# A change to a kernel

A Trainium2 kernel in Tile. Each change is traced through the code before it is run; then its result is given, and at the end why.

## The inputs

From the reference program:

~~~python
D_MODEL = 1024
BATCH = 1
SEQ = 512
DEPTH = 2
HEAD_DIM = 64
A_GROUPS = 4
A_WIDTH = A_GROUPS * HEAD_DIM
A_CHUNK = 128
B_HEADS = 4
B_WIDTH = B_HEADS * HEAD_DIM
RET_CHUNK = 128
ROPE_BASE = 10000.0
C_HEADS = 8
C_KV_HEADS = 2
C_WIDTH = C_HEADS * HEAD_DIM
C_KV_WIDTH = C_KV_HEADS * HEAD_DIM
CMP_BLOCK = 32
CMP_STRIDE = 16
SEL_BLOCK = 64
N_SEL = 8
WINDOW = 512
Q_BLOCK = 128
D_MIX = A_WIDTH + B_WIDTH + C_WIDTH
IN_COLS = 2 * A_WIDTH + 4 * B_WIDTH + C_WIDTH + 6 * C_KV_WIDTH + 3 * C_HEADS
D_FF = 2816
CONV_WIDTH = 3
DN_ALPHA = (2 * DEPTH) ** 0.25
DN_BETA = (8 * DEPTH) ** -0.25
LN_EPS = 1e-5
NEG = -1e30
BIG = 1e30
kernel_name = 'hymba_style_gmlp_retnet_nsa_deepnorm_block'
_first_inputs = setup_inputs
_narrow_inputs = setup_inputs
~~~

The reference program's inputs, by name, type and shape:

~~~text
x: float32 [1, 512, 1024]
c: float32 [1, 1024]
w_ada: float32 [2, 1024, 6144]
b_ada: float32 [2, 6144]
w_in: float32 [2, 1024, 2840]
a_ln_g: float32 [2, 4, 64]
a_ln_b: float32 [2, 4, 64]
a_ws: float32 [2, 4, 128, 128]
a_bs: float32 [2, 4, 128]
b_gn_g: float32 [2, 4, 64]
b_gn_b: float32 [2, 4, 64]
c_pos_k: float32 [2, 32, 64]
c_w1_k: float32 [2, 2048, 64]
c_w2_k: float32 [2, 64, 64]
c_pos_v: float32 [2, 32, 64]
c_w1_v: float32 [2, 2048, 64]
c_w2_v: float32 [2, 64, 64]
w_out: float32 [2, 1024, 1024]
ln1_g: float32 [2, 1024]
ln1_b: float32 [2, 1024]
w_up: float32 [2, 1024, 5632]
conv_w: float32 [2, 3, 5632]
conv_b: float32 [2, 5632]
w_down: float32 [2, 2816, 1024]
ln2_g: float32 [2, 1024]
ln2_b: float32 [2, 1024]
~~~

## The kernel

This version passes the check below. Parts that the changes do not touch are left out, as marked.

~~~python
import math
from contextlib import ExitStack
import numpy as np
import concourse.bass as bass
import concourse.tile as tile
from concourse import mybir
from concourse._compat import with_exitstack
F32 = mybir.dt.float32
F32R = mybir.dt.float32r
BF16 = mybir.dt.bfloat16
AF = mybir.ActivationFunctionType
OP = mybir.AluOpType
AX = mybir.AxisListType
P = 128
S = 512
D = 1024
NT = S // P
KD = D // P
L = 2
HD = 64
IN_COLS = 2840
DFF = 2816
NFF = DFF // P
# ... lines 24 to 28 left out
C_ZA, C_QB, C_KB, C_VB, C_GB = 0, 512, 768, 1024, 1280
# ... lines 30 to 40 left out
def _tables():
# ... lines 42 to 47 left out
    half = HD // 2
# ... lines 49 to 70 left out
class Weights:
    AHEAD = 2
# ... lines 73 to 76 left out
        self.raw = {}
        self.parts = {}
        self.slots = {}
# ... lines 80 to 82 left out
        t = self.pool.tile([P, 1024], F32, tag="wraw", name="wraw", bufs=3)
        for view, src in self.jobs[i][2]:
            self.nc.sync.dma_start(view(t), src)
        self.raw[i] = t
    def split(self, i):
        if i >= len(self.jobs) or i in self.parts:
            return
        key, n, srcs = self.jobs[i]
# ... lines 91 to 95 left out
        if key in self.slots:
            hi, lo = self.slots[key]()
        else:
            hi = self.pool.tile([P, 1024], F32R, tag="whi", name="whi", bufs=3)
# ... lines 100 to 103 left out
        for j, f in enumerate(views):
            src = t[:, :512].rearrange("p (a r n) -> p r a n", r=4, a=2) if len(views) > j + 1 else f(t)
            self.nc.scalar.copy(f(hi), src)
            eng = self.nc.gpsimd if key[0] in self.on_pool else self.nc.vector
            eng.tensor_tensor(f(lo), src, f(hi).bitcast(F32), op=OP.subtract)
        self.parts[i] = (hi, lo)
    def next(self, key, ahead=AHEAD, loads=3):
        i = self.i
        assert self.jobs[i][0] == key, (self.jobs[i][0], key)
        self.i += 1
        self.split(i)
        r = self.parts.pop(i)
        self.parts[i] = None
        raw = r.__class__ is not tuple
        for j in range(i + 1, i + 1 + ahead):
            if j < len(self.jobs) and self.jobs[j][1] != "raw":
                for j2 in range(i + 1, j):
                    self.load(j2)
                self.split(j)
        for j in range(i + 1, i + 1 + loads - raw):
            self.load(j)
        return r
@with_exitstack
def tile_trunk(ctx, tc, I, tab, out, layers=L):
    nc = tc.nc
    V, A, G, T = nc.vector, nc.scalar, nc.gpsimd, nc.tensor
    const = ctx.enter_context(tc.tile_pool(name="const", bufs=1))
    wpool = ctx.enter_context(tc.tile_pool(name="w", bufs=2))
    pool = ctx.enter_context(tc.tile_pool(name="sb", bufs=1))
# ... lines 133 to 137 left out
    def m4(name):
        return pool.tile([P, 1024], F32, tag="m4", name=name, bufs=5)
# ... lines 140 to 142 left out
        return pool.tile([P, 512], dt, tag="p", name="pt", bufs=PB)
    def hA(name, dt=F32R):
        return pool.tile([P, 4, 512], dt, tag="hA", name=name, bufs=4)
    def hB(name, dt=F32R):
        return pool.tile([P, 4, 512], dt, tag="hB", name=name, bufs=4)
    def h4(name, dt=F32R):
        return pool.tile([P, 2, 512], dt, tag="h4", name=name, bufs=1)
# ... lines 150 to 156 stand in the diff
    def job_cols(key, l, parts, k0=0, k1=KD):
        tot = sum(w for _, w in parts)
        kk = k1 - k0
        srcs = []
        off = 0
        for c0, w in parts:
            srcs.append((lambda t, off=off, w=w, tot=tot, kk=kk:
                         t[:, :kk * tot].rearrange("p (k n) -> p k n", k=kk)[:, :, off:off + w],
                         in_src(l, c0, w)[:, k0:k1, :]))
            off += w
        jobs.append((key, kk * tot, srcs))
    ADA_RUNS = {0: (0, D), 1: (3 * D, 4 * D), 2: (2 * D, 5 * D)}
    WO_EARLY = 1
    WO_ORDER = ([(cc, h) for h in range(2) for cc in range(WO_EARLY)] +
                [(cc, h) for cc in range(WO_EARLY, 4) for h in range(2)])
    ADA_AT = [n for n in range(4, 60) if n % 8 != 7]
    def ada_jobs(l, bank):
        wa = I["w_ada"][l].rearrange("(p k) n -> p k n", k=KD)
        return [(("ada", l, bank, k, h), "raw", [(lambda t: t[:, :D], wa[:, k, c0:c0 + D])])
                for k in range(KD) for h, c0 in enumerate(ADA_RUNS[bank])] + [None, None]
    def job_tm(key, l, parts):
        for h in range(2):
            job_cols(key + (h,), l, parts, 4 * h, 4 * h + 4)
    def job_rows(key, ap, r0, ncol, c0, nr):
        srcs = [(lambda t: t[:, :nr * ncol].rearrange("p (k n) -> p k n", k=nr),
                 ap[r0:r0 + nr * P, c0:c0 + ncol].rearrange("(k p) n -> p k n", p=P))]
        jobs.append((key, nr * ncol, srcs))
    VGK = ((0, 3), (3, 6), (6, 8))
    for l in range(layers):
        if l == 0:
            for k in range(KD):
                rowk = I["w_in"][0][k * P:(k + 1) * P, :]
                jobs.append((("s", k), 768, [(lambda t: t[:, :768], rowk[:, C_QC:C_QC + 768])]))
# ... lines 190 to 194 left out
        job_tm(("za0", l), l, [(C_ZA, 256)])
        job_tm(("za1", l), l, [(C_ZA + 256, 256)])
        for k0, k1 in VGK:
            job_cols(("vg", l, k0), l, [(C_VSL, 128), (C_VWN, 152)], k0, k1)
        for b, c0 in enumerate((C_KSL, C_KWN)):
            job_cols(("k", l, b), l, [(c0, P)])
# ... lines 201 to 207 stand in the diff
                j = aj.pop(0)
                if j:
                    jobs.append(j)
        jobs.extend(j for j in aj if j)
        for cc, h in WO_ORDER:
            job_rows(("wo", l, cc, h), I["w_out"][l], 512 * h, 256, cc * 256, 4)
        wu = I["w_up"][l]
        for ct in range(NFF):
            for b in range(2):
                job_rows(("up", l, ct, b), wu, 0, P, b * DFF + ct * P, KD)
        for kk in range(NFF):
            job_rows(("dn", l, kk), I["w_down"][l], kk * P, D, 0, 1)
    ws = Weights(nc, wpool, jobs)
    cin = const.tile([P, KD], F32, name="cin")
    nc.sync.dma_start(cin, I["c"].rearrange("b (p k) -> p (b k)", k=KD))
    ce = const.tile([P, KD], F32, name="ce")
    A.activation(ce, cin, AF.Exp, scale=-1.0)
    V.tensor_scalar(ce, ce, 1.0, None, op0=OP.add)
    V.reciprocal(ce, ce)
    V.tensor_tensor(ce, ce, cin, op=OP.mult)
# ... lines 228 to 231 left out
    ident = tabv("ident")
    cs = tabv("cs").rearrange("p (c s f) -> p c s f", c=NT, s=2)
    nc.sync.dma_start(ident, tab[:, :P])
    identb = const.tile([P, P], BF16, name="identb")
    cmaskb = const.tile([P, P], BF16, name="cmaskb")
# ... lines 237 to 249 left out
    XA = const.tile([P, NT, D], F32, name="xa")
    X = [XA[:, t, :] for t in range(NT)]
    def bcast_row(dst, src):
        load(dst, src[None, :].to_broadcast([P, src.shape[0]]))
    def ada_bank(l, bank):
        pm = ps()
        bt = ada_bias(l, bank)
        for k in range(KD):
            for h in range(2):
                raw = ws.next(("ada", l, bank, k, h))
                for a2 in range(2):
                    a = 2 * h + a2
                    T.matmul(pm[32 * a:32 * a + 32, :], ce[:, k:k + 1].to_broadcast([P, 32]), raw[:, a2 * 512:(a2 + 1) * 512],
                             start=(k == 0), stop=(k == KD - 1), tile_position=(0, 32 * a))
                yield
        yield from ada_finish(l, bank, pm, bt)
    def ada_dve(l, bank):
        accs = []
        bt = ada_bias(l, bank)
        for c0 in ADA_RUNS[bank]:
            acc = m4("acc")
            accs.append(acc)
            for k in range(KD):
# ... lines 273 to 279 stand in the diff
        pm = ps()
        for a in range(4):
            T.matmul(pm[32 * a:32 * a + 32, :], ones, accs[a // 2][:, (a % 2) * 512:(a % 2 + 1) * 512],
                     start=True, stop=True, tile_position=(0, 32 * a))
        yield
        yield from ada_finish(l, bank, pm, bt)
    def ada_bias(l, bank):
        bt = pool.tile([P, 512], F32, tag="adab", name="adab", bufs=1)
        for a in range(4):
            c0 = ADA_RUNS[bank][a // 2] + 512 * (a % 2)
            nc.gpsimd.dma_start(bt[32 * a:32 * a + 32, :], I["b_ada"][l][None, c0:c0 + 512].to_broadcast([32, 512]))
        return bt
    def ada_finish(l, bank, pm, bt):
        ms = pool.tile([P, 512], F32, tag="modg", name="modg", bufs=1) if bank == 2 else bt
        V.tensor_tensor(ms, pm, bt, op=OP.add)
        res = ms
        yield
        if bank != 2:
            pc = ps()
            for j in range(4):
                T.transpose(pc[:, j * P:(j + 1) * P], ms[:, j * P:(j + 1) * P], ident)
# ... lines 301 to 308 left out
    LAST = 4
# ... lines 310 to 312 left out
        for bank in range(3):
            yield from ada_dve(l, bank)
    def run(g):
        for _ in g:
            pass
    def params(l):
        rows = t2()[:68, :P]
        for j, nm in enumerate(("ln1_g", "ln1_b", "ln2_g", "ln2_b")):
            nc.sync.dma_start(rows[8 * j:8 * j + 8, :], I[nm][l].rearrange("(k p) -> k p", p=P))
        for j, nm in enumerate(("c_pos_k", "c_pos_v")):
            nc.sync.dma_start(rows[32 + 16 * j:48 + 16 * j, :],
                              I[nm][l].rearrange("(m a) d -> m (a d)", a=2))
# ... lines 325 to 328 left out
        pp = ps()
        T.transpose(pp[:, 0:68], rows, ident[:68, :68])
        for j in range(4):
            T.transpose(pp[:, 68 + 44 * j:112 + 44 * j], cw[:, j, :], ident[:44, :44])
        cols = pool.tile([P, 244], F32, tag="pcol", name="pcol", bufs=1)
        V.tensor_copy(cols, pp[:, :244])
# ... lines 335 to 337 left out
    def affine(mc, g=None, b=None):
        ab = pool.tile([P, 2, KD], F32, tag="ab", name="ab", bufs=1)
        if g is None:
            V.tensor_copy(ab[:, 0, :], mc[:, 1, :])
            V.tensor_copy(ab[:, 1, :], mc[:, 0, :])
        else:
            V.tensor_tensor(ab[:, 0, :], mc[:, 1, :], g, op=OP.mult)
# ... lines 345 to 356 stand in the diff
                o, i = h32[:, j * P:(j + 1) * P], pb[:, j * P:(j + 1) * P]
# ... lines 358 to 369 stand in the diff
        return h[k // 4][:, k % 4, :]
    def htok(h, k, t0, t1):
        j = k % 4
        v = h[k // 4].rearrange("p j n -> p (j n)").rearrange("p (t j n) -> p t j n", t=NT, n=P)
        return v[:, t0, j, :] if t1 == t0 + 1 else v[:, t0:t1, j, :]
    def norm64(x, gt, bt_, eng):
        xg = x.rearrange("p (n d) -> p n d", d=HD)
        ng = 8
        st = pool.tile([P, 4, ng], F32, tag="nst", name="nst", bufs=2)
        V.reduce_sum(st[:, 0, :], xg, axis=AX.X)
        V.tensor_scalar(st[:, 1, :], st[:, 0, :], -1.0 / HD, None, op0=OP.mult)
        V.tensor_tensor(xg, xg, st[:, 1, :, None].to_broadcast([P, ng, HD]), op=OP.add)
        sq = t2()
        A.activation(sq, x, AF.Square)
        V.reduce_sum(st[:, 2, :], sq.rearrange("p (n d) -> p n d", d=HD), axis=AX.X)
        V.tensor_scalar(st[:, 2, :], st[:, 2, :], 1.0 / HD, EPS, op0=OP.mult, op1=OP.add)
        G.tensor_tensor(st[:, 3, :], st[:, 2, :], mhalf[:, :ng], op=OP.pow)
        V.tensor_tensor(xg, xg, st[:, 3, :, None].to_broadcast([P, ng, HD]), op=OP.mult)
        xn = x.rearrange("p (n f) -> p n f", f=256)
        eng.tensor_tensor(xn, xn, gt[:, None, :].to_broadcast([P, 2, 256]), op=OP.mult)
        eng.tensor_tensor(xn, xn, bt_[:, None, :].to_broadcast([P, 2, 256]), op=OP.add)
    def compress_load(l):
        w1 = []
        for nm in ("c_w1_k", "c_w1_v"):
# ... lines 394 to 401 left out
    def compress_in(pk, pos):
        F = big("F")[:, :1024].rearrange("p (h g n m) -> p h g n m", h=2, g=2, n=32)
        for h in range(2):
            for g in range(2):
                for a in range(2):
                    src = pk[64 * g:64 * g + 64, :].rearrange("p (n m a) -> p a n m", n=32, a=2)[:, a]
                    V.tensor_tensor(F[64 * a:64 * a + 64, h, g], src,
                                    pos[64 * a:64 * a + 64, None, 8 * h:8 * h + 8].to_broadcast([64, 32, 8]),
                                    op=OP.add)
        return F
    def compress_mm(Fs, w1):
        pc = ps()
        for m in range(16):
            h = m // 8
            for j in range(2):
                T.matmul(pc[64 * j:64 * j + 64, :62], w1[j][:, m, :], Fs[j][:, h, :, h:h + 31, m % 8],
                         start=(m == 0), stop=(m == 15), tile_position=(0, 64 * j))
        return pc
    for l in range(layers):
        if l == 0:
            hh = [hA("hh0"), hA("hh1")]
            hl = [hA("hl0"), hA("hl1")]
        else:
# ... lines 425 to 438 stand in the diff
            for k in range(k0, k1):
                a, b = hx(hh, k, t, t + 1), hx(hl, k, t, t + 1)
                T.matmul(o, a, wh[:, k - k0, :], start=(first and k == 0), stop=False)
                T.matmul(o, a, wl[:, k - k0, :], start=False, stop=False)
                T.matmul(o, b, wh[:, k - k0, :], start=False, stop=(last and k == KD - 1))
        def tm_all(key, done):
            wts = []
            for tp in range(2):
                bank = ps()
                for h in range(2):
                    if not tp:
                        wts.append(ws.next(key + (h,)))
                    for s_ in range(2):
                        tm(wts[h], bank[:, s_ * 256:(s_ + 1) * 256], 2 * tp + s_, 256, 4 * h, 4 * h + 4,
                           s_ == 0, s_ == 1)
                        if h and s_:
                            done(tp, bank)
                        yield
        Q = [hB("q0"), hB("q1")] if l else None
        def put_q(r, pq):
            qa, qb = Q[0][:, r, :], Q[1][:, r, :]
            A.activation(qa[0:64], pq[0:64], AF.Copy, scale=HD ** -0.5)
            A.activation(qb[64:128], pq[64:128], AF.Copy, scale=HD ** -0.5)
            V.scalar_tensor_tensor(qa[64:128], pq[0:64], HD ** -0.5, qa[0:64].bitcast(F32),
                                   op0=OP.mult, op1=OP.subtract)
            V.scalar_tensor_tensor(qb[0:64], pq[64:128], HD ** -0.5, qb[64:128].bitcast(F32),
                                   op0=OP.mult, op1=OP.subtract)
        cmp_ps = []
        if l:
            par = next_par
            keys = [("kc", l), ("vc", l)] + [("q", l, r) for r in range(4)]
# ... lines 470 to 478 stand in the diff
                    fm(keys[j], banks[j], 1, wts[j])
                else:
                    banks.append(ps())
                    fm(keys[j], banks[j])
                if j < 2:
                    cmp_ps.append(compress_in(banks[j], par["pos"][j]))
                else:
                    put_q(j - 2, banks[j])
        else:
            ab = pool.tile([P, 2, KD], F32, tag="ab", name="ab", bufs=1)
            wa = I["w_ada"][0].rearrange("(p k) n -> p k n", k=KD)
            xv = I["x"][0].rearrange("(t p) d -> p t d", p=P)
            banks = [ps() for _ in range(6)]
            raws = {}
            def load_x(k):
                if k < KD:
# ... lines 495 to 506 left out
            def start_acc(k):
# ... lines 508 to 511 left out
                acc = pt()[:, :256 * n].rearrange("p (s n) -> p s n", s=2)
# ... lines 513 to 525 left out
            def start_h(k):
                acc = accs.pop(k)
# ... lines 528 to 531 left out
                h32 = t2()
# ... lines 533 to 554 left out
            for k in range(KD):
# ... lines 556 to 562 left out
                wh, wl = ws.next(("s", k), 0, 0)
# ... lines 564 to 581 left out
        PC, CS = [], []
        def cmp_scores(kc):
            for g in range(2):
# ... lines 585 to 588 left out
                CS.append(pool.tile([P, 512], F32, tag="yc", name="cs", bufs=2))
                V.tensor_tensor(CS[g], pc, mcmpb, op=OP.add)
        def cmp_softmax(tp):
# ... lines 592 to 599 left out
            sm = pool.tile([P, 3, 16], F32, tag="csm", name="csm", bufs=2)
# ... lines 601 to 636 left out
        A.activation(hk[:, :, 0:31], pc[:64, :62].rearrange("p (g n) -> p g n", g=2), AF.Gelu_apprx_tanh)
        for g in range(2):
            A.activation(hid[:, g, :, 0:31],
                         pc[64:128, None, g * 31:(g + 1) * 31].to_broadcast([64, 4, 31]), AF.Gelu_apprx_tanh)
        next(za1)
        pk, pv = ps(), ps()
        T.matmul(pk[:, 0:64], w2[0:64, :], hk.rearrange("p g n -> p (g n)"), start=True, stop=True)
        for g in range(2):
            T.matmul(pv[:, 64 * g:64 * g + 64], hid[:, g].rearrange("p r n -> p (r n)"),
                     w2[64:128, 0:64], start=True, stop=True)
        kc = pool.tile([P, 64], F32, tag="kc", name="kc", bufs=1)
        A.copy(kc, pk[:, 0:64])
        vcs = pool.tile([P, 2, 2, HD], F32, tag="vcs", name="vcs", bufs=1)
        for g in range(2):
            for s in range(2):
                V.tensor_scalar(vcs[:, g, s, :], pv[:, 64 * g:64 * g + 64],
                                tabv("vm")[:, s:s + 1], None, op0=OP.mult)
# ... lines 654 to 662 stand in the diff
        for k0, k1 in VGK:
            wt = ws.next(("vg", l, k0))
            for t in range(NT):
                tm(wt, pv[t][:, :280], t, 280, k0, k1, True, True)
        for t in range(NT):
            A.copy(VS[:, :, t, :], pv[t][:, :256].rearrange("p (b n) -> p b n", b=2))
            A.activation(gates[:, t, :], pv[t][:, 256:280], AF.Exp, scale=-1.0)
        gf = gates.rearrange("p t n -> p (t n)")
        V.tensor_scalar(gf, gf, 1.0, None, op0=OP.add)
        V.reciprocal(gf, gf)
        def gmlp():
# ... lines 674 to 678 left out
            for hf in range(2):
                norm64(Vv[:, hf * 512:(hf + 1) * 512], al[:, 0, :], al[:, 1, :], V)
                yield
# ... lines 682 to 690 left out
            for g in range(4):
                po = ps()
# ... lines 693 to 697 left out
        KH = hB("kh")
# ... lines 699 to 718 left out
        def retention():
# ... lines 720 to 722 left out
            R = [m4("rot").rearrange("p (c n) -> p c n", c=NT) for _ in range(2)]
            def rotate(pz, dst, c, zx):
                x = pz.rearrange("p (h s f) -> p h s f", h=4, s=2)
# ... lines 726 to 728 left out
                cosb = cs[:, c, 0, None, :].to_broadcast([P, 4, 32])
                sinb = cs[:, c, 1, None, :].to_broadcast([P, 4, 32])
# ... lines 731 to 735 left out
                V.tensor_tensor(d[:, :, 0, :], ta[:, :, 0, :], tb_[:, :, 0, :], op=OP.subtract)
                V.tensor_tensor(d[:, :, 1, :], ta[:, :, 1, :], tb_[:, :, 1, :], op=OP.add)
                dh = dst.rearrange("p (h d) -> p h d", h=4)
                G.tensor_tensor(dh, dh, zx[:, :, None].to_broadcast([P, 4, HD]), op=OP.mult)
            zx = tabv("zx")
            for j, nm in enumerate(("rq", "rk")):
                def put(tp, pz, j=j):
# ... lines 743 to 758 stand in the diff
            G.memset(st, 0.0)
            cdec = tabv("cdec")
            for c in range(NT):
                vbc = vb[:, c * 256:(c + 1) * 256]
                pT = ps()
                for j in range(2):
                    for pr in range(2):
                        T.transpose(pT[:, (2 * j + pr) * P:(2 * j + pr + 1) * P],
                                    R[j][:, c, pr * P:(pr + 1) * P], ident)
                qkT = t2()
                A.copy(qkT, pT)
                yield
                sT = t2()
                sT4 = sT.rearrange("p (h n) -> p h n", h=4)
                for e in range(2):
                    pS = ps()
                    rs = slice(64 * e, 64 * e + 64)
                    for pr in range(2):
                        T.matmul(pS[:, pr * P:(pr + 1) * P], qkT[rs, (2 + pr) * P:(3 + pr) * P],
# ... lines 778 to 787 left out
                yield
                po = ps()
                for h in range(4):
                    oo = po[:, h * HD:(h + 1) * HD]
                    T.matmul(oo, sT[:, h * P:(h + 1) * P], vbc[:, h * HD:(h + 1) * HD],
                             start=True, stop=(c == 0))
                    if c:
                        T.matmul(oo, qkT[:, (h // 2) * P:(h // 2 + 1) * P], st[:, h, :],
                                 start=False, stop=True)
                A.copy(o[:, c * 256:(c + 1) * 256], po[:, :256])
                if c < NT - 1:
                    for h in range(4):
                        rs = slice(64 * (h % 2), 64 * (h % 2) + 64)
                        src = pk[rs, (h // 2) * HD:(h // 2 + 1) * HD]
                        if c == 0:
                            V.tensor_copy(st[rs, h, :], src)
                        else:
                            V.scalar_tensor_tensor(st[rs, h, :], st[rs, h, :], cdec[rs, h // 2:h // 2 + 1],
                                                   src, op0=OP.mult, op1=OP.add)
                yield
# ... lines 808 to 814 stand in the diff
        def scores(hp, b, i):
            g = hp // 2
            n = P * (i + 1)
            if i == 1:
                bank = ps()
                o = [bank[:, e * 256:e * 256 + n] for e in range(2)]
            else:
# ... lines 822 to 830 stand in the diff
            else:
                for e in range(2):
                    V.reduce_max(sm[:, 0, e:e + 1], o[e], axis=AX.X, negate=True)
            pp = [pt(), pt()]
            for e in range(2):
                A.activation(pp[e][:, :n], o[e], AF.Exp, bias=sm[:, 0, e:e + 1], accum_out=sm[:, 1, e:e + 1])
            V.reciprocal(sm[:, 2, :], sm[:, 1, :])
            for e in range(2):
                c = 3 * (2 * hp + e) + 1 + b
                V.tensor_scalar(pp[e][:, :n], pp[e][:, :n], sm[:, 2, e:e + 1], gates[:, i, c:c + 1],
                                op0=OP.mult, op1=OP.mult)
            return pp
        def scores0(hp):
            g = hp // 2
            bank = ps()
# ... lines 846 to 854 stand in the diff
            pp = pt().rearrange("p (j n) -> p j n", j=4)
# ... lines 856 to 865 stand in the diff
                pb = ps()
                for j in range(i + 1):
                    T.transpose(pb[:, j * P:(j + 1) * P], pp[e][:, j * P:(j + 1) * P], ident)
                A.copy(PT[e][:, i:i + 3 * i + 1:3, :], pb[:, :(i + 1) * P].rearrange("p (j q) -> p j q", q=P))
        def pv_mm(hp, b, PT, po):
            g = hp // 2
            for j in range(NT):
                for e in range(2):
                    T.matmul(po[64 * e:64 * e + 64, j * P:], VS[:, b, j, 64 * g:64 * g + 64],
# ... lines 875 to 878 left out
            rs = slice(64 * (hp % 2), 64 * (hp % 2) + 64)
            for e in range(2):
                T.matmul(po[64 * e:64 * e + 64, :], vcs[rs, g, e, :], PC[g][rs], start=False, stop=True,
                         tile_position=(64 * (hp % 2), 64 * e))
            YC[hp] = pool.tile([P, 512], F32, tag="yc", name="yc", bufs=2)
            A.copy(YC[hp], po)
        def attention():
            units = [(hp, b, i) for hp in range(4) for b in range(2) for i in range(NT)]
# ... lines 887 to 889 left out
            for u, (hp, b, i) in enumerate(units):
# ... lines 891 to 897 left out
                if i == 0:
                    PT = [big("pT").rearrange("p (a q) -> p a q", q=P) for _ in range(2)]
                    if b == 0:
                        po = ps()
# ... lines 902 to 909 left out
        def filler():
# ... lines 911 to 916 left out
            for j, src in enumerate((U, RB["yb"])):
                s3 = src.rearrange("p (c f) -> p c f", c=NT)
                for f in range(2):
                    pb = ps()
                    for c in range(NT):
                        T.transpose(pb[:, c * P:(c + 1) * P], s3[:, c, f * P:(f + 1) * P], ident)
                    put_y(2 * j + f, pb)
                    yield
            for cc in range(WO_EARLY):
                wo_get(cc, 0)
                for tp in range(2):
                    wo_ps[cc, tp] = ps()
                    for s_ in range(2):
                        wo_mm(cc, 2 * tp + s_, wo_ps[cc, tp][:, s_ * 256:(s_ + 1) * 256], 0, 4, s_ == 0, False)
                        yield
        wo_ps = {}
        def pair_slots(*tags):
            tg = iter(tags)
            shape = {"big": ([P, 13 * P], 4), "m4": ([P, 1024], 5)}
            def one():
                t = next(tg)
                return pool.tile(shape[t][0], F32R, tag=t, name="wx", bufs=shape[t][1])[:, :1024]
            return lambda: (one(), one())
        ws.slots[("wo", l, 2, 1)] = pair_slots("big", "big")
# ... lines 941 to 952 stand in the diff
        def put_y(c, src):
            q, j = divmod(c, 4)
            A.copy(yh[q][:, j, :], src)
            sub(yl[q][:, j, :], src, yh[q][:, j, :])
        fg = filler()
        ypend = []
        due = 0.0
        for ev in attention():
            if ev is not None:
                ypend.append(ev[1])
            ev2 = None
            due += 1.0
            while due >= 1.0:
                due -= 1.0
                ev2 = next(fg, None) or ev2
# ... lines 968 to 970 left out
            if yh is not None:
# ... lines 972 to 974 left out
        run(fg)
        for m in ypend:
            put_y(4 + m, YC[m])
        def gate_row(l, goff):
            gr = m4("grow")
            for a in range(2):
                src = ada_out[l, 2][32 * (goff + a):32 * (goff + a) + 32, :]
                for q in range(4):
                    nc.sync.dma_start(gr[32 * q:32 * q + 32, a * 512:(a + 1) * 512], src)
            return gr
        def norm_rows(l, gname, bname, scale):
            lg_, lb_ = m4("lg"), m4("lb")
            bcast_row(lg_, I[gname][l])
            bcast_row(lb_, I[bname][l])
            if scale != 1.0:
                for r in (lg_, lb_):
                    tc.keep_in_program_order(A.mul(r, r, scale))
            return lg_, lb_
# ... lines 993 to 1010 stand in the diff
        h2l = [hB("h2l0"), hB("h2l1")]
        bst = [pool.tile([P, 4, 6], F32, tag="bst", name="bst", bufs=4) for _ in range(NT)]
        for cc in range(WO_EARLY):
            wo_get(cc, 1)
            c = slice(cc * 256, (cc + 1) * 256)
            for tp in range(2):
                po = wo_ps.pop((cc, tp))
                for s_ in range(2):
                    wo_mm(cc, 2 * tp + s_, po[:, s_ * 256:(s_ + 1) * 256], 4, 8, False, s_ == 1)
                tmp = t2().rearrange("p (s n) -> p s n", s=2)
                V.tensor_tensor(tmp, po.rearrange("p (s n) -> p s n", s=2),
                                gr[:, None, c].to_broadcast([P, 2, 256]), op=OP.mult)
                xs = XA[:, 2 * tp:2 * tp + 2, c]
                G.tensor_tensor(xs, xs, tmp, op=OP.add)
                for t in (2 * tp, 2 * tp + 1):
                    V.bn_stats(bst[t][:, cc, :], X[t][:, c])
        for cc in range(WO_EARLY, 2):
            for hf in range(2):
                wo_get(cc, hf)
            for t in range(NT):
                po = ps()[:, :256]
# ... lines 1032 to 1049 stand in the diff
            if ct < 16:
                return GT[ct // 4][:, ct % 4, :]
            return GX[(ct - 16) // 3][:, (ct - 16) % 3, :]
# ... lines 1053 to 1059 stand in the diff
                if not got:
                    wts.append(ws.next(("up", l, ct, b)))
                    pas.append(ps())
                for k in range(KD):
# ... lines 1064 to 1074 stand in the diff
            if ct == GAINS_AT - 2:
                n_up = norm_rows(l, "ln1_g", "ln1_b", ALPHA)
            if GAINS_AT <= ct < GAINS_AT + NT:
                gains(ct - GAINS_AT, *n_up)
            if ct == 16:
                GX.extend([big("gx")[:, :1536].rearrange("p (a n) -> p a n", a=3) for _ in range(2)])
            ts_ = []
            pas = up_ps.pop(ct) if ct in up_ps else up_mm(ct)
            for b in range(2):
                pa = pas[b]
                a = t2()
                cx = b * NFF + ct
                A.activation(a, pa, AF.Identity, bias=cwc[:, 3, cx:cx + 1], scale=cwc[:, 2, cx:cx + 1])
                V.scalar_tensor_tensor(a[:, 1:], pa[:, :-1], cwc[:, 1, cx:cx + 1], a[:, 1:], op0=OP.mult, op1=OP.add)
                V.scalar_tensor_tensor(a[:, 2:], pa[:, :-2], cwc[:, 0, cx:cx + 1], a[:, 2:], op0=OP.mult, op1=OP.add)
                ts_.append(a)
            A.activation(ts_[0], ts_[0], AF.Silu)
            V.tensor_tensor(gsl(ct), ts_[0], ts_[1], op=OP.mult)
            for _ in range(3):
                next(ahead, None)
# ... lines 1095 to 1098 left out
        pd = [[ps() for _ in range(2)] for _ in range(NT)]
        if l + 1 < layers:
            ab = affine(ada_out[l + 1, 0], par["ln2g"], par["ln2b"])
            nxt_h = ([hA("hh0"), hA("hh1")], [hA("hl0"), hA("hl1")])
        bst = [pool.tile([P, 4, 6], F32, tag="bst", name="bst", bufs=4) for _ in range(NT)]
        for ct in range(NFF - LAST, NFF):
# ... lines 1105 to 1107 left out
            ws.slots["dn", l, ct] = slot
        gtail = []
        def gsplit(ct):
            if ct <= NFF - LAST:
                gh, gl = pt(F32R), pt(F32R)
            else:
                if not gtail:
                    gtail.extend(big("gt", F32R)[:, :1536].rearrange("p (a n) -> p a n", a=3) for _ in range(2))
                gh, gl = [g[:, ct - (NFF - LAST) - 1, :] for g in gtail]
            A.copy(gh, gsl(ct))
# ... lines 1118 to 1127 stand in the diff
            gp = gs.pop(ct)
            for t in range(NT):
                for half in range(2):
                    down(t, half, ct, gp, wt)
        wts = {}
        for ct in range(NFF - LAST, NFF):
# ... lines 1134 to 1141 stand in the diff
            G.tensor_scalar(nb[:, 1:2], nb[:, 0:1], -1.0, None, op0=OP.mult)
            A.activation(X[t][:, c0:c1], X[t][:, c0:c1], AF.Identity, bias=nb[:, 1:2], scale=mv[:, 3:4])
        def row_op(eng, t, row, op, c0, c1):
            tc.keep_in_program_order(eng.tensor_tensor(X[t][:, c0:c1], X[t][:, c0:c1], row[:, c0:c1], op=op))
        def put(t, c0, c1):
            nc.sync.dma_start(out[0, t * P:(t + 1) * P, c0:c1], X[t][:, c0:c1])
# ... lines 1148 to 1163 stand in the diff
            elif t == NT - 2:
                norm_act(t, mv, 0, D)
                row_op(G, t, lgr, OP.mult, 0, TC)
            else:
                row_op(V, t - 1, lgr, OP.mult, TC, D)
                row_op(V, t - 1, lbr, OP.add, TC, D)
                put(t - 1, TC, D)
                row_op(G, t - 1, lbr, OP.add, 0, TC)
                put(t - 1, 0, TC)
                for c in (slice(0, 512), slice(512, D)):
                    V.scalar_tensor_tensor(X[t][:, c], X[t][:, c], mv[:, 0:1], lgr[:, c], op0=OP.subtract, op1=OP.mult)
# ... lines 1175 to 1182 stand in the diff
        'c_pos_k', 'c_w1_k', 'c_w2_k', 'c_pos_v', 'c_w1_v', 'c_w2_v', 'w_out', 'ln1_g', 'ln1_b',
        'w_up', 'conv_w', 'conv_b', 'w_down', 'ln2_g', 'ln2_b']
_OUTS = [((1, S, D), 'float32')]
def kernel(**inputs):
    import concourse.bacc as _bacc
    from concourse.bass_utils import run_bass_kernel_spmd as _run
    nc = _bacc.Bacc("TRN2", target_bir_lowering=False, num_devices=1)
# ... lines 1190 to 1203 left out
~~~

## The check

Each version is built for the chip and then run in the instruction-level simulator with its race detector on. The run must end, and the outputs must be finite and agree with the reference within bounds. A version can fail by a data race, a semaphore race, a deadlock, NaN or inf, wrong values, a read of memory that it has not written, or a refusal by the build. The simulator fills memory that was never written with NaN and refuses most reads of bytes that still belong to an earlier tile. Tile gives a tile its slot at its first write; tiles of one tag take their slots in the order in which the code first writes them, while other ready work may be reordered; a deadlock over slots is found when the kernel is built.

## Change 1, to the kernel above

~~~diff
--- before.py
+++ after.py
@@ -150,7 +150,10 @@
     def load(dst, src):
         tc.keep_in_program_order(nc.sync.dma_start(dst, src))
     def sub(o, a, hi):
-        V.tensor_tensor(o, a, hi.bitcast(F32), op=OP.subtract)
+        return V.tensor_tensor(o, a, hi.bitcast(F32), op=OP.subtract)
+    pin = tc.keep_in_program_order
+    def loose(i):
+        return i
     jobs = []
     def in_src(l, c0, w):
         return I["w_in"][l].rearrange("(k p) n -> p k n", p=P)[:, :, c0:c0 + w]
@@ -201,7 +204,7 @@
         aj = [j for bank in (1, 2) for j in ada_jobs(l, bank)] if l == 0 else []
         for n in range(32):
             if n % 8 in (0, 2):
-                nm, c0 = (("rq", C_QB), ("rk", C_KB), ("rv", C_VB), ("rg", C_GB))[n // 8]
+                nm, c0 = (("rq", C_QB), ("rk", C_KB), ("rg", C_GB), ("rv", C_VB))[n // 8]
                 h = n % 8 // 2
                 job_cols((nm, l, h), l, [(c0, 256)], 4 * h, 4 * h + 4)
             if n in ADA_AT and aj:
@@ -273,7 +276,7 @@
                 raw = big("araw")[:, :D]
                 nc.gpsimd.dma_start(raw, I["w_ada"][l].rearrange("(p k) n -> p k n", k=KD)[:, k, c0:c0 + D])
                 if k == 0:
-                    V.tensor_scalar(acc, raw, ce[:, 0:1], None, op0=OP.mult)
+                    pin(V.tensor_scalar(acc, raw, ce[:, 0:1], None, op0=OP.mult))
                 else:
                     V.scalar_tensor_tensor(acc, raw, ce[:, k:k + 1], acc, op0=OP.mult, op1=OP.add)
                 yield
@@ -345,12 +348,12 @@
             V.tensor_tensor(ab[:, 1, :], mc[:, 1, :], b, op=OP.mult)
             V.tensor_tensor(ab[:, 1, :], ab[:, 1, :], mc[:, 0, :], op=OP.add)
         return ab
-    def to_h(t, src, ab, hh, hl):
+    def to_h(t, src, ab, hh, hl, dve=loose):
         for q in range(2):
             pb = ps()
             for j in range(4):
                 c = 4 * q + j
-                T.transpose(pb[:, j * P:(j + 1) * P], src[:, c * P:(c + 1) * P], ident)
+                pin(T.transpose(pb[:, j * P:(j + 1) * P], src[:, c * P:(c + 1) * P], ident))
             h32 = t2()
             for j in range(4):
                 c = 4 * q + j
@@ -358,12 +361,13 @@
                 if j % 2:
                     A.activation(o, i, AF.Identity, bias=ab[:, 1, c:c + 1], scale=ab[:, 0, c:c + 1])
                 else:
-                    V.tensor_scalar(o, i, ab[:, 0, c:c + 1], ab[:, 1, c:c + 1], op0=OP.mult, op1=OP.add)
+                    dve(V.tensor_scalar(o, i, ab[:, 0, c:c + 1], ab[:, 1, c:c + 1], op0=OP.mult, op1=OP.add))
             hi = hh[q].rearrange("p j n -> p (j n)")[:, t * 512:(t + 1) * 512]
             A.copy(hi, h32)
-            sub(hl[q].rearrange("p j n -> p (j n)")[:, t * 512:(t + 1) * 512], h32, hi)
-    def mm3(o, lh, ll, rh, rl, first, last):
-        T.matmul(o, lh, rh, start=first, stop=False)
+            dve(sub(hl[q].rearrange("p j n -> p (j n)")[:, t * 512:(t + 1) * 512], h32, hi))
+            yield
+    def mm3(o, lh, ll, rh, rl, first, last, at=loose):
+        at(T.matmul(o, lh, rh, start=first, stop=False))
         T.matmul(o, lh, rl, start=False, stop=False)
         T.matmul(o, ll, rh, start=False, stop=last)
     def hpart(h, k):
@@ -425,14 +429,14 @@
             hh, hl = nxt_h
         def hx(h, k, t0, t1):
             return htok(h, k, t0, t1) if l else hpart(h, k)[:, t0 * P:t1 * P]
-        def fm(key, o, part=None, wt=None):
+        def fm(key, o, part=None, wt=None, at=loose):
             wt = wt or ws.next(key)
             n0, n1 = (0, 512) if part is None else (256 * part, 256 * part + 256)
             for k in range(KD):
                 c = slice(k * P, (k + 1) * P)
                 oo = o[:, n0:n1].rearrange("p (t n) -> p t n", n=P) if l else o[:, n0:n1]
                 mm3(oo, wt[0][:, c], wt[1][:, c], hx(hh, k, n0 // P, n1 // P), hx(hl, k, n0 // P, n1 // P),
-                    k == 0 and n0 == 0, k == KD - 1 and n1 == 512)
+                    k == 0 and n0 == 0, k == KD - 1 and n1 == 512, loose if k else at)
             return wt
         def tm(wt, o, t, n, k0, k1, first, last):
             wh, wl = [w[:, :(k1 - k0) * n].rearrange("p (k n) -> p k n", n=n) for w in wt]
@@ -470,9 +474,9 @@
             banks, wts = [], []
             for j in range(4):
                 if j == 2:
-                    last_h()
+                    run(last_h())
                 banks.append(ps())
-                wts.append(fm(keys[j], banks[j], 0))
+                wts.append(fm(keys[j], banks[j], 0, at=pin))
             w1, w2 = compress_load(l)
             for j in range(6):
                 if j < 4:
@@ -654,9 +658,6 @@
         next(za1)
         cmp_scores(kc)
         run(za1)
-        if l:
-            for t in range(2, NT):
-                last_gains(t)
         VS = h4("vs", F32).rearrange("p b (t n) -> p b t n", t=NT)
         gates = pool.tile([P, NT, 24], F32, tag="gates", name="gates", bufs=1)
         pv = [ps() for _ in range(NT)]
@@ -743,16 +744,16 @@
                     for s in range(2):
                         rotate(pz[:, s * 256:(s + 1) * 256], R[j][:, 2 * tp + s, :], 2 * tp + s,
                                zx[:, 4 * j:4 * j + 4])
+                    if l and not tp:
+                        last_gains(2 + j)
                 yield from tm_all((nm, l), put)
             vb, gb = m4("vb"), m4("gb")
-            yield from tm_all(("rv", l), lambda tp, pz: A.copy(vb[:, tp * 512:(tp + 1) * 512], pz))
             def put_g(tp, pz):
                 d = gb[:, tp * 512:(tp + 1) * 512]
-                A.activation(d, pz, AF.Exp, scale=-1.0)
-                V.tensor_scalar(d, d, 1.0, None, op0=OP.add)
-                V.reciprocal(d, d)
-                V.tensor_tensor(d, d, pz, op=OP.mult)
+                A.activation(d, pz, AF.Tanh, scale=0.5)
+                V.scalar_tensor_tensor(d, d, 1.0, pz, op0=OP.add, op1=OP.mult)
             yield from tm_all(("rg", l), put_g)
+            yield from tm_all(("rv", l), lambda tp, pz: A.copy(vb[:, tp * 512:(tp + 1) * 512], pz))
             yield "projected"
             o = R[0].rearrange("p c n -> p (c n)")
             st = pool.tile([P, 4, HD], F32, tag="state", name="state", bufs=1)
@@ -808,7 +809,7 @@
             for hf in range(2):
                 hs = slice(hf * 512, (hf + 1) * 512)
                 norm64(o[:, hs], bl[:, 0, :], bl[:, 1, :], V)
-                V.tensor_tensor(gb[:, hs], gb[:, hs], o[:, hs], op=OP.mult)
+                V.scalar_tensor_tensor(gb[:, hs], gb[:, hs], 0.5, o[:, hs], op0=OP.mult, op1=OP.mult)
                 yield
             RB["yb"] = gb
         YC = {}
@@ -822,9 +823,14 @@
                 o = [ps()[:, :n] for e in range(2)]
             for e in range(2):
                 qs = Q[g][:, 2 * (hp % 2) + e, i * P:(i + 1) * P]
-                T.matmul(o[e], qs, KH[:, 2 * b + g, :n], start=True, stop=False)
+                T.matmul(o[e], qs, KH[:, 2 * b + g, :n], start=(not e or i > 1), stop=False)
                 T.matmul(o[e], qs, KL[:, 2 * b + g, :n], start=False, stop=False)
-                T.matmul(o[e][:, i * P:n], identb, cmaskb, start=False, stop=True)
+            if i == 1:
+                T.matmul(bank.rearrange("p (e n) -> p e n", e=2)[:, :, P:n], identb,
+                         cmaskb[:, None, :].to_broadcast([P, 2, P]), start=False, stop=True)
+            else:
+                for e in range(2):
+                    T.matmul(o[e][:, i * P:n], identb, cmaskb, start=False, stop=True)
             sm = pool.tile([P, 4, 2], F32, tag="sm", name="sm", bufs=4)
             if i == 1:
                 V.reduce_max(sm[:, 0, :], bank.rearrange("p (e n) -> p e n", e=2)[:, :, :n], axis=AX.X, negate=True)
@@ -846,9 +852,10 @@
             for e in range(2):
                 o = bank[:, e * 256:(e + 1) * 256].rearrange("p (b n) -> p b n", b=2)
                 qs = Q[g][:, 2 * (hp % 2) + e, :P]
-                T.matmul(o, qs, KH[:, g::2, :P], start=True, stop=False)
+                T.matmul(o, qs, KH[:, g::2, :P], start=not e, stop=False)
                 T.matmul(o, qs, KL[:, g::2, :P], start=False, stop=False)
-                T.matmul(o, identb, cmaskb[:, None, :].to_broadcast([P, 2, P]), start=False, stop=True)
+            T.matmul(bank.rearrange("p (j n) -> p j n", j=4), identb, cmaskb[:, None, :].to_broadcast([P, 4, P]),
+                     start=False, stop=True)
             sm = pool.tile([P, 4, 2], F32, tag="sm", name="sm", bufs=4).rearrange("p (a c) b -> p a (c b)", a=2)
             b4 = bank.rearrange("p (j n) -> p j n", j=4)
             V.reduce_max(sm[:, 0, :], b4, axis=AX.X, negate=True)
@@ -856,10 +863,9 @@
             for j in range(4):
                 A.activation(pp[:, j, :], b4[:, j, :], AF.Exp, bias=sm[:, 0, j:j + 1], accum_out=sm[:, 1, j:j + 1])
             V.reciprocal(sm[:, 1, :], sm[:, 1, :])
-            for j in range(4):
-                c = 3 * (2 * hp + j // 2) + 1 + j % 2
-                V.tensor_scalar(pp[:, j, :], pp[:, j, :], sm[:, 1, j:j + 1], gates[:, 0, c:c + 1],
-                                op0=OP.mult, op1=OP.mult)
+            V.tensor_tensor(sm[:, 1, :].rearrange("p (e b) -> p e b", e=2), sm[:, 1, :].rearrange("p (e b) -> p e b", e=2),
+                            gates[:, 0, 6 * hp:6 * hp + 6].rearrange("p (e k) -> p e k", k=3)[:, :, 1:3], op=OP.mult)
+            V.tensor_tensor(pp, pp, sm[:, 1, :, None].to_broadcast([P, 4, P]), op=OP.mult)
             return [[pp[:, 2 * e + b, :] for e in range(2)] for b in range(2)]
         def transposes(i, pp, PT):
             for e in range(2):
@@ -941,12 +947,12 @@
         ws.slots[("wo", l, 3, 0)] = pair_slots("big", "big")
         ws.slots[("wo", l, 3, 1)] = pair_slots("m4", "m4")
         wo = {}
-        def wo_mm(cc, t, po, k0=0, k1=8, first=True, last=True):
+        def wo_mm(cc, t, po, k0=0, k1=8, first=True, last=True, at=loose):
             sl = slice(t * P, (t + 1) * P)
             for k in range(k0, k1):
                 wh, wl = wo[cc, k // 4]
                 mm3(po, hpart(yh, k)[:, sl], hpart(yl, k)[:, sl], wh[:, k % 4, :], wl[:, k % 4, :],
-                    first and k == 0, last and k == 7)
+                    first and k == 0, last and k == 7, loose if k > k0 else at)
         def wo_get(cc, hf, ahead=Weights.AHEAD):
             wo[cc, hf] = [w.rearrange("p (k n) -> p k n", k=4) for w in ws.next(("wo", l, cc, hf), ahead)]
         yh = yl = None
@@ -993,18 +999,20 @@
         def gains(t, lgr, lbr):
             tc.keep_in_program_order(V.tensor_tensor(X[t], X[t], lgr, op=OP.mult))
             tc.keep_in_program_order(V.tensor_tensor(X[t], X[t], lbr, op=OP.add))
-        def resid(t, c0, n, o, gr, eng):
+        def resid(t, c0, n, o, gr, eng, dve=loose):
             tmp = t2()[:, :n]
-            V.tensor_tensor(tmp, o, gr[:, c0:c0 + n], op=OP.mult)
-            eng.tensor_tensor(X[t][:, c0:c0 + n], X[t][:, c0:c0 + n], tmp, op=OP.add)
-        def stats(t, st, nst):
+            dve(V.tensor_tensor(tmp, o, gr[:, c0:c0 + n], op=OP.mult))
+            i = eng.tensor_tensor(X[t][:, c0:c0 + n], X[t][:, c0:c0 + n], tmp, op=OP.add)
+            if eng is V:
+                dve(i)
+        def stats(t, st, nst, dve=loose):
             mv = pool.tile([P, 4], F32, tag="mv", name="mv", bufs=4)
-            V.bn_aggr(mv[:, 0:2], st[:, :nst, :])
+            dve(V.bn_aggr(mv[:, 0:2], st[:, :nst, :]))
             G.tensor_scalar(mv[:, 2:3], mv[:, 1:2], EPS, None, op0=OP.add)
             G.tensor_tensor(mv[:, 3:4], mv[:, 2:3], mhalf[:, 0:1], op=OP.pow)
             return mv
-        def normalize(t, mv):
-            V.tensor_scalar(X[t], X[t], mv[:, 0:1], mv[:, 3:4], op0=OP.subtract, op1=OP.mult)
+        def normalize(t, mv, dve=loose):
+            dve(V.tensor_scalar(X[t], X[t], mv[:, 0:1], mv[:, 3:4], op0=OP.subtract, op1=OP.mult))
         gr = gate_row(l, 0)
         ab = affine(ada_out[l, 1], par["ln1g"], par["ln1b"])
         h2h = [hB("h2h0"), hB("h2h1")]
@@ -1032,18 +1040,20 @@
                 wo_mm(cc, t, po)
                 resid(t, cc * 256, 256, po, gr, V if t == NT - 1 else G)
                 V.bn_stats(bst[t][:, cc, :], X[t][:, cc * 256:(cc + 1) * 256])
+        TO_H = [(2, 2), (2, 3), (3, 3)]
         for cc in range(2, 4):
             for hf in range(2):
                 wo_get(cc, hf)
         for t in range(NT):
             for cc in range(2, 4):
                 po = ps()[:, :256]
-                wo_mm(cc, t, po)
+                wo_mm(cc, t, po, at=pin)
                 resid(t, cc * 256, 256, po, gr, V if t == NT - 1 else G)
                 V.bn_stats(bst[t][:, cc, :], X[t][:, cc * 256:(cc + 1) * 256])
+                if (t, cc) in TO_H:
+                    b = TO_H.index((t, cc))
+                    run(to_h(b, X[b], ab, h2h, h2l))
             normalize(t, stats(t, bst[t], 4))
-            if t:
-                to_h(t - 1, X[t - 1], ab, h2h, h2l)
         ws.slots["up", l, 1, 1] = pair_slots("m4", "m4")
         GT = [hA(f"g{q}", F32) for q in range(4)]
         def gsl(ct):
@@ -1053,7 +1063,7 @@
         GX = []
         cwc = par["cw"]
         ahead = ada_ahead(l + 1) if l + 1 < layers else iter(())
-        def up_mm(ct, part=None, got=None):
+        def up_mm(ct, part=None, got=None, at=loose):
             wts, pas = got or ([], [])
             n0, n1 = (0, 512) if part is None else (256 * part, 256 * part + 256)
             for b in range(2):
@@ -1064,11 +1074,11 @@
                     c = slice(k * P, (k + 1) * P)
                     mm3(pas[b][:, n0:n1].rearrange("p (t n) -> p t n", n=P), wts[b][0][:, c], wts[b][1][:, c],
                         htok(h2h, k, n0 // P, n1 // P), htok(h2l, k, n0 // P, n1 // P),
-                        k == 0 and n0 == 0, k == KD - 1 and n1 == 512)
+                        k == 0 and n0 == 0, k == KD - 1 and n1 == 512, loose if k else at)
             return pas if part is None else (wts, pas)
-        first = [up_mm(0, 0)]
-        to_h(NT - 1, X[NT - 1], ab, h2h, h2l)
-        first.append(up_mm(1, 0))
+        first = [up_mm(0, 0, at=pin)]
+        run(to_h(NT - 1, X[NT - 1], ab, h2h, h2l))
+        first.append(up_mm(1, 0, at=pin))
         up_ps = {ct: up_mm(ct, 1, first[ct])[1] for ct in range(2)}
         gr = gate_row(l, 2)
         for ct in range(NFF):
@@ -1118,10 +1128,10 @@
             sub(gl, gsl(ct), gh)
             return gh, gl
         gs = {0: gsplit(0)}
-        def down(t, half, ct, gp, wt):
+        def down(t, half, ct, gp, wt, at=loose):
             sl = slice(t * P, (t + 1) * P)
             wh, wl = [w[:, half * 512:(half + 1) * 512] for w in wt]
-            mm3(pd[t][half], gp[0][:, sl], gp[1][:, sl], wh, wl, ct == 0, ct == NFF - 1)
+            mm3(pd[t][half], gp[0][:, sl], gp[1][:, sl], wh, wl, ct == 0, ct == NFF - 1, at)
         for ct in range(NFF - LAST):
             wt = ws.next(("dn", l, ct))
             gs[ct + 1] = gsplit(ct + 1)
@@ -1134,8 +1144,8 @@
             wts[ct] = ws.next(("dn", l, ct))
             if ct + 1 < NFF:
                 gs[ct + 1] = gsplit(ct + 1)
-        def finish(t, mv):
-            to_h(t, X[t], ab, *nxt_h)
+        def finish(t):
+            return to_h(t, X[t], ab, *nxt_h, dve=pin)
         def norm_act(t, mv, c0, c1):
             nb = pool.tile([P, 2], F32, tag="nb", name="nb", bufs=2)
             G.tensor_tensor(nb[:, 0:1], mv[:, 0:1], mv[:, 3:4], op=OP.mult)
@@ -1148,16 +1158,22 @@
         for t in range(NT):
             for half in range(2):
                 for ct in range(NFF - LAST, NFF):
-                    down(t, half, ct, gs[ct], wts[ct])
+                    down(t, half, ct, gs[ct], wts[ct], loose if ct > NFF - LAST else pin)
+            if l + 1 < layers:
+                for half in range(2):
+                    resid(t, half * 512, 512, pd[t][half], gr, V, pin)
+                    pin(V.bn_stats(bst[t][:, half, :], X[t][:, half * 512:(half + 1) * 512]))
+                mv = stats(t, bst[t], 2, pin)
+                fin = finish(t - 1) if t else iter(())
+                next(fin, None)
+                normalize(t, mv, pin)
+                run(fin)
+                continue
             for half in range(2):
                 resid(t, half * 512, 512, pd[t][half], gr, V if t == NT - 1 else G)
                 V.bn_stats(bst[t][:, half, :], X[t][:, half * 512:(half + 1) * 512])
             mv = stats(t, bst[t], 2)
-            if l + 1 < layers:
-                normalize(t, mv)
-                if t:
-                    finish(t - 1, None)
-            elif t < NT - 2:
+            if t < NT - 2:
                 V.scalar_tensor_tensor(X[t], X[t], mv[:, 0:1], lgr, op0=OP.subtract, op1=OP.mult)
                 V.scalar_tensor_tensor(X[t], X[t], mv[:, 3:4], lbr, op0=OP.mult, op1=OP.add)
                 put(t, 0, D)
@@ -1175,8 +1191,9 @@
                     V.scalar_tensor_tensor(X[t][:, c], X[t][:, c], mv[:, 3:4], lbr[:, c], op0=OP.mult, op1=OP.add)
                     put(t, c.start, c.stop)
         if l + 1 < layers:
+            ws.slots["q", l + 1, 1] = pair_slots("m4", "m4")
             def last_h(done=finish):
-                done(NT - 1, None)
+                return done(NT - 1)
             def last_gains(t, gains=gains, lgr=lgr, lbr=lbr):
                 gains(t, lgr, lbr)
 _INS = ['x', 'c', 'w_ada', 'b_ada', 'w_in', 'a_ln_g', 'a_ln_b', 'a_ws', 'a_bs', 'b_gn_g', 'b_gn_b',
~~~

### Trace

1. Hunks in order.
 - `sub` returns its instruction; `pin` and `loose` are new names.
 - The job list swaps rg and rv.
 - The first accumulate of `ada_dve` (tag m4) is pinned.
 - `to_h` becomes a generator with pinned transposes and an optional pin on DVE; `mm3` gains `at`.
 - `fm` and the layer-1 start: first matmuls pinned, `run(last_h())`.
 - `last_gains` leaves the place before VS and goes into the `put` of retention (lgr and lbr, tag m4, live longer).
 - `put_g` uses Tanh; rg comes before rv; the final multiply gains 0.5.
 - `scores` and `scores0`: start flags, one mask matmul per bank, gates folded into `sm`.
 - `wo_mm`, `resid`, `stats` and `normalize` gain pins; `TO_H` places three `to_h` calls.
 - `up_mm`, `down` and `finish` are pinned; the tail of layer 0 is reordered.
 - `ws.slots["q", l + 1, 1]` takes two m4 tiles.

2. Job order. `next` asserts `self.jobs[i][0] == key`. The list now gives rq, rk, rg, rv at n = 0/2, 8/10, 16/18, 24/26. Retention consumes rq and rk in its loop, then `tm_all(("rg", l), put_g)`, then rv. Column bases travel with their names. The ada jobs stay at the same n. The orders agree.

3. Gate arithmetic. Before: z / (1 + exp(-z)). Now d = tanh(z/2), then (d + 1)·z, then (gb·0.5)·o. Since sigmoid(z) = 0.5(1 + tanh(z/2)), the product is equal. `scalar_tensor_tensor(d, d, 1.0, pz, ...)` has one PSUM input and one from SBUF, so the limit of one PSUM tensor input is kept. Tanh is an ordinary ScalarE function.

4. Generator conversion: is some `to_h` call created and never driven? The calls are `run(to_h(b, ...))`, `run(to_h(NT - 1, ...))` and `finish`, which returns the generator. `finish` is driven by `next(fin, None)` then `run(fin)`, and by `run(last_h())`, where `last_h` returns `done(NT - 1)`. For t = 0 the stand-in is `iter(())`. Each generator yields twice, after q = 0 and q = 1, and `run` exhausts the rest. `finish` reads `ab` and `nxt_h` late; the layer-1 branch before `last_h` rebinds neither. All are driven.

5. `TO_H` dependencies. At t=2, cc=2 comes `to_h(0)`, at t=2, cc=3 `to_h(1)`, at t=3, cc=3 `to_h(2)`. `normalize(0)` and `normalize(1)` stand at the ends of t=0 and t=1, and `normalize(2)` at the end of t=2, all earlier in code. `up_mm(0, 0)` reads tokens 0 and 1, both written. `to_h(3)` follows it, and part 1 of both column tiles comes after. Every block is written before its read.

6. `scores`, i = 1. `bank` holds e=0 in columns 0–255 and e=1 in 256–511. The first matmul has start=True and clears the bank's bits; e=1 has start=False, meets clear bits and overwrites, which the Trainium skill's PSUM page names as an idiom for disjoint columns. All 512 columns then have their bits set, so the mask matmul on `[:, :, P:n]` adds. For i = 2, 3, `i > 1` makes start true for each e in its own bank, and the mask remains per e. With i = 0, e = 1 would lack a start in its own bank; `scores0` carries the i = 0 work for both b, but its dispatch is among the left-out attention lines. Would moving the masks to the end break an open group? There is now only one start per bank, so nothing clears e=0's bits.

7. `scores0`. e=0 fills columns 0–255 with start, e=1 fills 256–511 without, and the mask covers [P, 4, 128] = 512 columns, one bank. The gate: column 3(2hp + e) + 1 + b equals index 6hp + 3e + (1 + b), which is what `k=3` and `[:, :, 1:3]` select. `sm[:, 1, :]` has j = 2e + b, so "(e b)" matches. The product is broadcast along 128 columns of pp. Same values, equal shapes.

8. Pinned tail of layer 0, PSUM. `pd` takes eight banks. At t=0 no transpose occurs, since `fin` is empty. At t=1, `resid(0)` and `resid(1)` have been issued before `finish(0)`, so four banks are released by earlier instructions. DVE order at t=1: resid, bn_stats, bn_aggr, `to_h(0)` q0, `normalize(1)`, `to_h(0)` q1. `to_h(0)` needs `normalize(0)`, from t=0. `normalize(1)` needs the two GpSimd operations after bn_aggr, and nothing in them waits on q0 or q1. At t=3, `finish(2)` reads X[2], normalized at t=2; X[3] is left for `last_h`. Pins follow code order and each dependency points backwards, so no cycle appears.

9. Weight slots for q1. The layer-1 start holds kc, vc, q0 and q1 while the second halves wait; `whi` has 3 slots. With q1's first matmul pinned, a fourth pair in that tag would be a doubtful wait. The new slot entry moves it to m4. q1 is split at the latest by `next(("vc", 1))` with ahead=2; the entry is set at the end of layer 0, and the last dn `next` splits ahead only as far as vc. Its size is 8·128 = 1024 columns, as `pair_slots` gives. m4 then holds lgr, lbr, the old gr (last read by `resid` of t=3) and two wx: five of five. That fits even with gr still live.

10. `ada_dve` pin. The column loop holds two acc tiles, plus gr and the two rows of `n_up`: five. Next-bank accs can wait on the matmul with `ones`, which precedes them in code. The wx pair for `up` 1,1 is read before the ct loop. In code order the count never exceeds five in the printed lines.

11. Moved `last_gains`: do lgr and lbr, now alive until rk, exhaust m4? R0 is first written in the rq `put`, R1 in the rk `put` before `last_gains(3)`. If U and Vv (their tags are not printed) both sat in m4 and Vv were still live, the sum would be lgr, lbr, U, Vv, R0, R1 = 6, with R1 waiting for a later release. If `gmlp` has finished with Vv first, it is lgr, lbr, U, R0, R1 = 5, then gb and vb take the rows' slots. The filler's opening lines are left out, so that order is not visible. One printed fact helps: U, R0, R1, vb and gb already make five through the retention, so Vv, if in m4, must be released before the last projection tile. Whether that is before R1 is not shown. This remains the open risk.

12. Values of the moved gains. `2 + j` gives 2 and 3 once each, at tp = 0. X[2] and X[3] are transposed by `finish(2)` and `last_h` earlier in code, and the next residual update of X in layer 1 stands after `run(fg)`. `last_gains` keeps `gains`, lgr and lbr as defaults, so layer 1's new `gains` does not replace them. The order is kept.

13. Weighing. Arithmetic, masks, start bits, generators and first writes agree. The riskiest new access is R1's first write while lgr and lbr are live; the five-slot count closes it if `gmlp` has let go of Vv, which the unseen lines decide. No certain fault was found, so a pass is forecast, with a slot deadlock as the main alternative.

Verdict before the run: it passes the check (chance of passing: 80 in 100).

### Result

The version passed the check. It also gave the right result on a Trainium2 chip.

## Why change 1 passed

A near version deadlocked:

~~~text
DeadlockException: Deadlock detected!
Tile ab_8975 (needed by I-8976, InstTensorTensor from kernel.py::347) is waiting for a slot of tag 'ab' (without tag= or offset=, a tile's tag is its name) of pool 'sb' (bufs=1); all of that tag's slots are held by ab_5494.
Tile whi_6406 (needed by I-6408, InstTensorCopy from kernel.py::106) is waiting for a slot of tag 'whi' (without tag= or offset=, a tile's tag is its name) of pool 'w' (bufs=3); all of that tag's slots are held by whi_6136, whi_6144, whi_6374.
[cut]
~~~

From that version to this one:

~~~diff
--- before.py
+++ after.py
@@ -1192,4 +1192,5 @@
                     put(t, c.start, c.stop)
         if l + 1 < layers:
+            ws.slots["q", l + 1, 1] = pair_slots("m4", "m4")
             def last_h(done=finish):
                 return done(NT - 1)
~~~

The weak point is the start of layer 1. `wts.append(fm(keys[j], banks[j], 0, at=pin))` runs the first half of four weight pairs, and all four stay needed until `fm(keys[j], banks[j], 1, wts[j])`. Tag `whi` has `bufs=3`. The pairs for kc, vc and q0 fill it; q1's split, done by `next` on vc through `ahead=2`, asks for a fourth.

`ws.slots["q", l + 1, 1] = pair_slots("m4", "m4")` puts q1's pair into tag m4, set before that split and after the last `dn` fetch, which splits ahead only as far as vc.

The near version lacks only that line. Its message shows `whi_6406`, needed by a copy in `split`, waiting while `whi_6136`, `whi_6144` and `whi_6374` hold the tag: likely q1 against kc, vc and q0. Likely the pinned DVE work of `last_h`, traced behind q1's split, keeps the later second halves from releasing a slot; the cut message does not print that edge, nor the body of `keep_in_program_order`. `ab_8975` behind `ab_5494` is likely a consequence, since `last_h` reads the older `ab`.

The deciding rule is in code and message: three slots cannot hold four live pairs. The kernel before this change has the same `bufs=3`, but its `to_h` was unpinned on DVE, so a second half could likely go first.

The trace in hindsight. The forecast was right. Step 9 decided it: four pairs, three `whi` slots, q1 moved to m4 before its split; the near run bears this out. The pass settles the open doubt of step 11 for this build: m4 finds a slot for R1 without a deadlock. That step rested on the left-out start of the filler and on unprinted tags for U and Vv. Step 10 and the m4 count of step 9 also rested on printed lines alone, and step 6 left the i = 0 dispatch unseen. The last step named R1 as the riskiest access, though the near run points to q1's weight pair.

To carry over. When a change pins instructions around several weight pairs whose later uses come after, count the pairs live at once against the tag's `bufs`, and check that any pair moved to another tag has its entry set before its split.
